# A change to a kernel

A Trainium2 kernel in raw Bass. Each change is traced through the code before it is run; then its result is given, and at the end why.

## The inputs

From the reference program:

~~~python
D_MODEL = 1024
BATCH = 1
SEQ = 512
DEPTH = 2
DEC_BATCH = 8
DEC_SEQ = 4
PAST_LEN = 4096
PAGE_SIZE = 128
N_MIXERS = 2
N_LRU = (DEPTH + 1) // 2
N_GDN = DEPTH // 2
CONV_W = 4
LRU_WIDTH = D_MODEL
LRU_BLOCKS = 4
LRU_BW = LRU_WIDTH // LRU_BLOCKS
LRU_C = 8.0
GDN_HEADS = 8
GDN_DK = 128
GDN_DV = 128
GDN_QK = GDN_HEADS * GDN_DK
GDN_VW = GDN_HEADS * GDN_DV
GDN_CONV_DIM = 2 * GDN_QK + GDN_VW
GDN_IN_DIM = GDN_CONV_DIM + GDN_VW + 2 * GDN_HEADS
GDN_CHUNK = 64
MEM_LEN = 256
XA_HEADS = 4
XA_HD = D_MODEL // XA_HEADS
D_FF = 3 * D_MODEL
N_EXPERTS = 8
TOP_K = 2
D_FF_EXPERT = D_FF // 2
DN_ALPHA = (2 * DEPTH) ** 0.25
DN_BETA = (8 * DEPTH) ** -0.25
LN_EPS = 1e-5
RMS_EPS = 1e-6
kernel_name = "hybrid_rglru_gdn_memxattn_decode_step"
~~~

The reference program's inputs, by name, type and shape:

~~~text
x_prompt: float32 [1, 512, 1024]
x_sample: float32 [8, 4, 1024]
mem_prompt: float32 [1, 256, 1024]
state_lru_h: float32 [1, 8, 1024]
state_lru_conv: float32 [1, 8, 3, 1024]
state_gdn_s: float32 [1, 8, 8, 128, 128]
state_gdn_conv: float32 [1, 8, 3, 3072]
cache_mem_k: float32 [2, 8, 256, 4, 256]
cache_mem_v: float32 [2, 8, 256, 4, 256]
ln_g: float32 [2, 3, 1024]
ln_b: float32 [2, 3, 1024]
xa_wq: float32 [2, 1024, 1024]
xa_wk: float32 [2, 1024, 1024]
xa_wv: float32 [2, 1024, 1024]
xa_wo: float32 [2, 1024, 1024]
lru_w_in: float32 [1, 1024, 2048]
lru_conv_w: float32 [1, 4, 1024]
lru_conv_b: float32 [1, 1024]
lru_gate_w: float32 [1, 4, 256, 512]
lru_gate_b: float32 [1, 4, 512]
lru_lambda: float32 [1, 1024]
lru_w_out: float32 [1, 1024, 1024]
gdn_w_in: float32 [1, 1024, 4112]
gdn_conv_w: float32 [1, 4, 3072]
gdn_a_log: float32 [1, 8]
gdn_dt_bias: float32 [1, 8]
gdn_norm_g: float32 [1, 128]
gdn_w_out: float32 [1, 1024, 1024]
ffn_w_gu: float32 [1, 1024, 6144]
ffn_w_down: float32 [1, 3072, 1024]
moe_router: float32 [1, 1024, 8]
moe_w_gu: float32 [1, 8, 1024, 3072]
moe_w_down: float32 [1, 8, 1536, 1024]
~~~

## The kernel

This version passes the check below. Parts that the changes do not touch are left out, as marked.

~~~python
import concourse.bass as bass
from concourse import mybir
from contextlib import ExitStack
P = 128
D, KT = 1024, 8
TP, NB, TS = 512, 8, 4
NS = NB * TS
T = TP + NS
HT = T // 2
CW, HIST = 4, 3
EXTP = HIST + TP
SEG = HIST + TS
EXT = EXTP + NB * SEG
CONV = EXT - HIST
NL, NLN = 2, 6
XH, XD, MEM, MT = 4, 256, 256, 2
GH, C, NC = 8, 128, 4
# ... lines 18 to 24 stand in the diff
CAPS = (208, 192, 168, 160, 144, 136, 128, 128)
CMAX = max(CAPS)
BASE = tuple(sum(CAPS[:r]) for r in range(8))
# ... lines 28 to 34 left out
RING, PAIRS = 3, NB
SLOTS = 16 + 8 + 4 * 8 + HALVES * 36 + GH * 4 + 8 + 4 * 8 + NE * 36
# ... lines 37 to 45 left out
_COLS = [("lcw", 8 * 4), ("lcb", 8), ("lgb", 16), ("lam", 8), ("h0", 64), ("lhist", 192),
         ("lng", 48), ("lnb", 48), ("gcw", 96), ("ng", 1), ("router", 64), ("wba", 128),
         ("dtb", 1), ("alog", 1), ("eps5", 1), ("eps6", 1), ("iota", 8)]
# ... lines 49 to 53 left out
_TABS = [("ident", 128), ("ones", 128), ("mincl", 128), ("levels", LEVELS * 128), ("smincl", 32), ("smask", NB)]
# ... lines 55 to 59 left out
class Serial:
    def __init__(self, eng, sem):
        self.eng, self.sem, self.base, self.k, self.total = eng, sem, 0, 0, 0
    def __call__(self, ins, sem=None, val=None):
        if sem is None:
# ... lines 65 to 71 left out
def repeat(eng, n, body, chain=None, inner=None):
    if chain is None:
        body(0)
        if n > 1:
            with eng.Fori(1, n) as i:
                body(i)
        return
    start, before = chain.base + chain.k, chain.total
    chain.base, chain.k = start, 0
    body(0)
    length = chain.total - before
    if inner is not None:
        eng.sem_inc(inner, 1)
    if n > 1:
        with eng.Fori(1, n) as i:
            chain.base, chain.k = start + i * length, 0
            body(i)
    chain.base, chain.k, chain.total = start + n * length, 0, before + n * length
def ge(eng, sem, val):
    if isinstance(val, int) and val <= 0:
        return
    eng.wait_ge(sem, val)
def trunk(nc, I, O):
    F, R = mybir.dt.float32, mybir.dt.float32r
    ALU, ACT, AX = mybir.AluOpType, mybir.ActivationFunctionType, mybir.AxisListType
    MUL, ADD, SUB = ALU.mult, ALU.add, ALU.subtract
    ds = bass.ds
    with ExitStack() as ctx:
        def sb(name, shape, dt=F):
            return ctx.enter_context(nc.sbuf_tensor(name, shape, dt))
        def sem(name):
            return ctx.enter_context(nc.semaphore(name))
# ... lines 104 to 106 left out
        xh = sb("xh", [P, KT, T], R)
        xl = sb("xl", [P, KT, T], R)
# ... lines 109 to 118 left out
        lnsq = sb("lnsq", [P, 2, T])
        lnr = sb("lnr", [P, T])
        ps = ctx.enter_context(nc.psum_tensor("ps", [P, 8, 512], F))
# ... lines 122 to 140 left out
        def pc(name, a=0, b=None):
            lo, hi = PO[name]
            return par[:, lo + a:(hi if b is None else lo + b)]
        def tc(name, a=0, b=None):
            lo, hi = TO[name]
            return tab[:, lo + a:(hi if b is None else lo + b)]
        ident, ones = tc("ident"), tc("ones")
        def pair(i):
            return ps[:, 2 * i:2 * i + 2, 0:HT]
        def two(v):
            return v.rearrange("p (h c) -> p h c", h=2)
# ... lines 152 to 161 left out
        lru_ext, lru_conv = sem("lru_ext"), sem("lru_conv")
        lru_gate_full, lru_gate_ev = sem("lru_gate_full"), sem("lru_gate_ev")
        lru_gelu, lru_act, lru_dve, lru_y, lru_yh = (sem("lru_gelu"), sem("lru_act"), sem("lru_dve"),
# ... lines 165 to 171 stand in the diff
        mem_in, kv_ev = sem("mem_in"), sem("kv_ev")
        q_ev, c_in, c_used = sem("q_ev"), [sem(f"c_in{i}") for i in range(RING)], sem("c_used")
        ss_pe, ss_act, ss_dve = sem("ss_pe"), sem("ss_act"), sem("ss_dve")
# ... lines 175 to 180 left out
        f_silu, f_h, f_hh, f_hl, f_y = sem("f_silu"), sem("f_h"), sem("f_hh"), sem("f_hl"), sem("f_y")
# ... lines 182 to 236 left out
        S_MOE = S_O[1] + 8
# ... lines 238 to 244 left out
        def landed(l, i):
            per = (PAIRS - i % RING + RING - 1) // RING
# ... lines 247 to 321 left out
        def _(sp):
# ... lines 323 to 364 left out
            for r in range(NE):
                e = sp.value_load(R_ki[0:1, r:r + 1], min_val=0, max_val=NE - 1)
                for q in range(36):
                    slot = S_MOE + 36 * r + q
                    j = slot % RAW
                    sp.wait_ge(w_used, slot + 1 - RAW)
# ... lines 371 to 374 left out
        def _(pool):
            nc.gpsimd.memset(flat(lnsq)[:, 0:D], 0.0).then_inc(zeroed, 1)
# ... lines 377 to 444 left out
        def _(pe):
            mm = nc.tensor.matmul
            def lin_steps(slot, direct, par_, i, ah, al, fresh=None, per=6, signals=(ln_xh, ln_xl)):
                pe.wait_ge(w_split, slot + (1 - direct))
                c = 0
                for n, (w, a) in enumerate(((wh, ah), (wl, ah), (wh, al))):
                    for k in range(KT):
                        if fresh is not None and n != 1:
                            pe.wait_ge(signals[n // 2], fresh + k + 1)
                        for h in range(2):
                            last = mm(ps[:, 2 * i + h, 0:HT], w[:, par_, k, :], a[:, k, h * HT:(h + 1) * HT],
                                      start=(n == 0 and k == 0), stop=(n == 2 and k == KT - 1))
                            c += 1
                            if c == 6 * KT:
                                last.then_inc(w_used, 1)
                            if c % per == 0:
                                yield
            def lin_tile(*args, **more):
# ... lines 463 to 488 stand in the diff
                for t in range(lo, hi):
                    if l == 0 and 8 <= t < 12 and t % 4 < 2:
                        pe.wait_ge(lru_gelu, 2 + t % 4 + 1)
                    elif l == 0 and t >= 12 and t % 4 < 2:
                        pe.wait_ge(lru_gelu, 6 + t % 4 + 1)
                    elif t >= 2:
                        pe.wait_ge(kv_ev, 16 * l + t - 1)
                    slot = kv_at(l, t)
                    pe.wait_ge(w_in[slot % RAW], 16 * (slot // RAW + 1))
                    b, q = 2 * (t % 2), slot % RAW
                    if t < 8:
                        for k in range(KT):
                            last = mm(ps[:, b, 0:MEM], raw[:, q, k, :], A_mem[:, k, :], start=(k == 0), stop=(k == KT - 1))
                    else:
                        for mt in range(MT):
                            for k in range(KT):
                                last = mm(ps[:, b, mt * P:(mt + 1) * P], A_mem[:, k, mt * P:(mt + 1) * P], raw[:, q, k, :],
                                          start=(k == 0), stop=(k == KT - 1))
                    last.then_inc(w_used, 1)
            def attention(l):
                linear(S_Q[l], (20, 32)[l], xh, xl, q_ev, 8 * l, fresh=KT * 3 * l)
                pe.wait_ge(q_ev, 8 * (l + 1))
                def scores(i):
                    pe.wait_ge(c_in[i % RING], 16 * landed(l, i))
                    for b in range(2):
                        for kk in range(2):
                            for h in range(XH):
                                last = mm(ps[h * NS:(h + 1) * NS, 2, 0:MEM], A_diag[:, 2 * h + kk, 2 * i + b, :],
# ... lines 517 to 519 left out
                def values(i):
                    pe.wait_ge(c_in[i % RING], 16 * landed(l, i))
                    for b in range(2):
                        for mt in range(MT):
                            for h in range(XH):
                                last = mm(ps[h * NS:(h + 1) * NS, 2, 0:XD], A_diag[:, mt * XH + h, 2 * (i - 4) + b, :],
                                          A_ring[i % RING][:, b, mt * D + h * XD:mt * D + (h + 1) * XD],
# ... lines 527 to 539 left out
                for h in range(XH):
# ... lines 541 to 570 left out
                    for dt in range(2):
                        for mt in range(MT):
                            last = mm(ps[:, dt, :], A_v[:, mt, (2 * h + dt) * P:(2 * h + dt + 1) * P], A_pt[:, mt, :],
# ... lines 574 to 581 left out
                pe.wait_ge(pa_ol, XH * (l + 1))
                linear(S_O[l], (20, 32)[l], xh, xl, z_ready, KT * (2 * l + 1))
            def experts(n, slot, direct, e0, first_ln):
# ... lines 585 to 595 stand in the diff
                        up(0)
                        with pe.Fori(1, FT // 2) as g:
                            up(g)
                    else:
                        with pe.Fori(0, FT // 2) as g:
                            up(g)
                    pe.wait_ge(f_hl, e12 + FT)
                    def down(g):
                        for q in range(4 * FT):
                            d, f = divmod(q, FT)
                            s, k = divmod(q, KT)
                            if k == 0:
                                pe.wait_ge(w_split, e36 + g * 6 + (24 + s + 1 - direct))
                            if f == 0:
                                ge(pe, f_y, e8 + g * 4 + (d - 3))
                            w_parts = ((wh, hh), (wh, hl), (wl, hh))
                            for m, (w, a) in enumerate(w_parts):
                                for h in range(2):
                                    last = mm(ps[:, 2 * d + h, 0:HT], w[:, s % 2, k, :], a[:, f, h * HT:(h + 1) * HT],
                                              start=(f == 0 and m == 0), stop=(f == FT - 1 and m == 2))
                            if k == KT - 1:
                                last.then_inc(w_used, 1)
                    pe.sem_inc(passed, 1)
                    if isinstance(e, int) and e + e0 == 0:
                        down(0)
                        down(1)
                    else:
                        with pe.Fori(0, 2) as g:
                            down(g)
                repeat(pe, n, one)
            def project(h, per=6, fresh=None):
                for j in range(4):
                    if j:
                        pe.wait_ge(d_ext, 3 * h + j)
                    else:
                        ge(pe, d_z, h)
                    yield from lin_steps(S_GDN + 4 * h + j, 32, j % 2, 0, xh, xl, per=per, fresh=None if j else fresh)
            def lru_rec(b):
                for j in range(2):
                    if b % 2 == 0:
                        pe.wait_ge(kv_ev, 2 * b + 7 + j)
# ... lines 637 to 669 left out
            pe.wait_ge(kv_ev, 16)
# ... lines 671 to 676 left out
            pe.wait_ge(f_y, KT * HALVES)
# ... lines 678 to 681 left out
            for k in range(KT):
                pe.wait_ge(ln_x, KT * 2 + k + 1)
# ... lines 684 to 839 left out
            def fill(n):
                for _ in range(n):
                    next(following, None)
# ... lines 843 to 855 left out
            linear(S_GOUT, 32, hh, hl, z_ready, KT * 2)
            layer_norm(3)
            attention(1)
            layer_norm(4)
            def turn_tokens(lo, hi):
                for i in range(lo, hi):
# ... lines 862 to 868 left out
            for k in range(KT):
                pe.wait_ge(ln_x, KT * 4 + k + 1)
                for tt in range(NT):
                    n = P if tt < NC else NS
                    last = mm(ps[0:n, tt, 0:NE], x[:, k, tt * P:tt * P + n], pc("router", 8 * k, 8 * k + 8),
                              start=(k == 0), stop=(k == KT - 1))
                if k == KT - 1:
                    last.then_inc(r_pe, 1)
                if k == 3:
                    turn_tokens(0, EARLY)
            pe.wait_ge(r_dve, LOADED)
            turn_tokens(EARLY, EARLY + 4)
            pe.wait_ge(r_act, TRIANGLE)
            pe.wait_ge(r_dve, CHOSEN)
            mm(ps[:, 4, 0:(NT + 1) * 8], M_tri, R_sel.rearrange("p a b -> p (a b)"), start=True, stop=False)
            mm(ps[:, 4, 0:(NT + 1) * 8], ones, R_cum.rearrange("p a b -> p (a b)"), start=False, stop=True).then_inc(r_pe, 1)
# ... lines 885 to 907 left out
            def expert(r):
                c, e12, e36 = CAPS[r], r * FT, S_MOE + r * 36
                pe.wait_ge(m_xe, KT // 2 * (r + 1))
                for q in range(24):
                    slot, g, j = e36 + q, q // 4, q % 4
                    if j % 2 == 0:
                        ge(pe, m_h, e12 + g * 2 + (j // 2 - 1))
                    pe.wait_ge(w_in[slot % RAW], 16 * (slot // RAW + 1))
                    for k in range(KT):
                        last = mm(ps[:, j // 2, (j % 2) * c:(j % 2 + 1) * c], raw[:, slot % RAW, k, :], M_x[:, r % 2, k, 0:c],
# ... lines 918 to 923 left out
                pe.wait_ge(m_h, e12 + FT)
                for q in range(KT * FT):
                    d, f = divmod(q, FT)
                    slot, k = e36 + 24 + q // KT, q % KT
                    if k == 0:
                        pe.wait_ge(w_in[slot % RAW], 16 * (slot // RAW + 1))
                    if f == 0 and d >= 2:
                        pe.wait_ge(m_yt, r * KT + (d - 1))
                    last = mm(ps[:, 2 + d % 2, 0:c], raw[:, slot % RAW, k, :], M_h[:, f, 0:c],
# ... lines 933 to 939 left out
            with pe.If(over > 0):
                pe.wait_ge(r_dve, GATES)
                for tt in range(NC):
                    nc.tensor.transpose(ps[0:NE, 5, tt * P:(tt + 1) * P], R_gp[:, tt, :], ident)
                nc.tensor.transpose(ps[0:NE, 6, 0:NS], R_gp[0:NS, NC, :], ident[0:NS, 0:NS]).then_inc(r_pe, 1)
# ... lines 945 to 951 stand in the diff
                    expert(r)
                turn(NE - 1, KT - 1)
# ... lines 954 to 966 left out
        def _(act):
# ... lines 968 to 976 left out
            def kv(l, t):
                act.wait_ge(w_used, kv_at(l, t) + 1)
                if l == 1 and t < 4:
                    s(A(A_st[:, t, :], ps[:, 2 * (t % 2), 0:MEM], ACT.Copy), kv_ev, 16 * l + t + 1)
                elif t < 8:
                    s(A(A_k[:, t, :], ps[:, 2 * (t % 2), 0:MEM], ACT.Copy), kv_ev, 16 * l + t + 1)
                else:
                    s(A(A_v[:, :, (t - 8) * P:(t - 7) * P], ps[:, 2 * (t % 2), 0:MEM].rearrange("p (a b) -> p a b", b=P),
                        ACT.Copy), kv_ev, 16 * l + t + 1)
            kv(0, 0)
            kv(0, 1)
            gate_weights(0)
            act.wait_ge(ld_x, 16)
            for k in range(KT):
                s(A(xh[:, k, :], x[:, k, :], ACT.Copy), x_split_h, k + 1)
                if k in (1, 5):
                    kv(0, 2 + k // 4)
            for t in range(4, 8):
                kv(0, t)
            act.wait_ge(zeroed, 1)
            for i in range(ZEROS):
                n = min(P, ROWS - i * P)
# ... lines 999 to 1029 stand in the diff
                act.dma_start(O["mem_k"][l], A_k).then_inc(out_done, 16)
                act.dma_start(O["mem_v"][l], A_v).then_inc(out_done, 16)
            def piece(l, i):
                act.dma_start(A_ring[i], I["cache"][l, 2 * i:2 * i + 2].rearrange("i p c -> p i c")).then_inc(c_in[i], 16)
            def attention(l):
                for t in range(8):
                    act.wait_ge(w_used, S_Q[l] + t + 1)
                    s(A(two(A_q[:, t, :]), pair(t % 2), ACT.Copy, scale=XD ** -0.5), q_ev, 8 * l + t + 1)
                def weigh(h):
                    n = XH * l + h
                    act.wait_ge(pa_max, n + 1)
                    for tt in range(4):
                        s(A(A_p[:, tt, :], ps[:, 4 + tt // 2, (tt % 2) * MEM:(tt % 2 + 1) * MEM], ACT.Exp,
                            bias=A_nm[:, tt:tt + 1], accum_out=A_rs[:, tt:tt + 1]), pa_exp, 4 * n + tt + 1)
                weigh(0)
                for h in range(XH):
# ... lines 1046 to 1050 left out
                    if h == 1:
                        act.wait_ge(ss_dve, 4 * l + S_MAX)
                        s(A(A_sp, ps[:, 2, 0:MEM], ACT.Exp, bias=A_snm, accum_out=A_srs), ss_act, 4 * l + S_EXP)
# ... lines 1054 to 1059 left out
                    s(A(xh[:, 2 * h:2 * h + 2, 0:TP], ps[:, 0:2, :], ACT.Copy), pa_oh, n + 1)
# ... lines 1061 to 1063 left out
            def experts(n, slot, e0, gated):
                def one(e):
                    e36, e12 = e * 36 + slot, (e + e0) * FT
                    def up(g):
                        for j in range(2):
                            act.wait_ge(w_used, e36 + g * 4 + (2 * j + 1))
                            ge(act, f_h, e12 + g * 2 + (j - 1))
                            s(A(two(F_s[:, j, :]), pair(2 * j), ACT.Silu), f_silu, e12 + g * 2 + (j + 1))
                            act.wait_ge(f_h, e12 + g * 2 + (j + 1))
                            s(A(hh[:, ds(g * 2 + j, 1), :], F_h[:, j:j + 1, :], ACT.Copy), f_hh, e12 + g * 2 + (j + 1))
                    repeat(act, FT // 2, up, s, passed)
# ... lines 1075 to 1101 left out
            def decays(b):
                for j in range(2):
                    act.wait_ge(lru_dve, 6 * b + j + 1)
                    s(A(L_a[:, j, :], L_r[:, j, :], ACT.Exp, scale=-1.0))
# ... lines 1106 to 1114 left out
            for b in range(BLK - 1):
# ... lines 1116 to 1123 left out
                if b == 0:
                    for t in range(8, 12):
                        kv(0, t)
# ... lines 1127 to 1129 left out
            kv(0, 12)
            root(b, 0)
            root(b, 1)
            kv(0, 13)
            high_part(b, 0)
            kv(0, 14)
            high_part(b, 1)
            kv(0, 15)
            kv_out(0)
            act.wait_ge(lru_y, 8)
# ... lines 1140 to 1157 stand in the diff
            s(A(two(B_r[1])[0:GH], pair(2)[0:GH], ACT.Sigmoid), b_act, BETA)
            act.wait_ge(b_dve, ARGUMENT)
            s(A(B_r[5][0:GH, :], B_r[5][0:GH, :], ACT.Exp, scale=-1.0))
            s(A(B_r[9][0:GH, 0:1], pc("alog")[0:GH, :], ACT.Exp), b_act, RATE)
            def ext(h, j):
                act.wait_ge(w_used, S_GDN + 4 * h + j + 1)
                ge(act, d_conv, 3 * (h - 1) + j + 1)
                s(A(G_ext[:, j, HIST:HIST + HT], ps[:, 0, 0:HT], ACT.Copy))
                s(A(G_ext[:, j, HIST + HT:HIST + TP], ps[:, 1, 0:TP - HT], ACT.Copy))
                s(A(G_ext[:, j, EXTP:EXT].rearrange("p (a b) -> p a b", b=SEG)[:, :, HIST:SEG],
                    ps[:, 1, TP - HT:HT].rearrange("p (a b) -> p a b", b=TS), ACT.Copy), d_ext, 3 * h + j + 1)
            def conv_state(h):
                ge(act, d_cso, 16 * h)
# ... lines 1171 to 1175 left out
            def gate_z(h):
                act.wait_ge(w_used, S_GDN + 4 * h + 4)
                ge(act, d_on, h - 2)
                s(A(two(G_z[h % 3]), pair(0), ACT.Silu), d_z, h + 1)
            def rows(h):
                ge(act, d_at, h)
                for r, dst in enumerate((G_gc, G_be)):
                    act.dma_start(dst, I["scratch"][r, h:h + 1, :].to_broadcast((P, T))).then_inc(d_row, 16)
            def history(h):
                ge(act, d_conv, 3 * (h - 1) + 1)
                act.dma_start(G_hist, I["gdn_hist"][h].rearrange("p (a b) -> p a b", a=3)).then_inc(d_hist, 16)
            def silu(h, j):
                act.wait_ge(d_conv, 3 * h + j + 1)
                s(A(G_qkv[h % 2][:, j, :], G_qkv[h % 2][:, j, :], ACT.Silu), d_silu, 3 * h + j + 1)
                if j < 2:
                    ge(act, d_qk, 2 * (h - 1) + j + 1)
                    s(A(G_rs[:, j, :], G_qkv[h % 2][:, j, :], ACT.Square), d_sq, 2 * h + j + 1)
            def log_length(h, j):
                act.wait_ge(d_ss, 2 * h + j + 1)
                s(A(two(G_rs[:, j, :]), pair(1), ACT.Ln, bias=pc("eps6")), d_log, 2 * h + j + 1)
# ... lines 1196 to 1253 left out
            def head(h):
# ... lines 1255 to 1277 left out
                act.preload_act_table_set("silu_and_others")
# ... lines 1279 to 1287 left out
                s(A(G_swt, ps[:, 5, 0:NS], ACT.Copy, scale=-1.0))
                s(A(G_wt, ps[:, 4, :].rearrange("p (a b) -> p a b", b=P), ACT.Copy, scale=-1.0), d_wte, h + 1)
# ... lines 1290 to 1308 left out
            out_scale(GH - 1)
            out_high(GH - 1)
            act.wait_ge(d_cso, 16 * GH)
# ... lines 1312 to 1324 stand in the diff
                w = P if tt < NC else NS
                act.wait_ge(t_tr, i + 1)
                s(A(T_x[0:w, tt, 512 * hf:512 * hf + 512], ps[0:w, TBANK[i], :], ACT.Copy), t_h, i + 1)
            act.wait_ge(r_dve, DIFFERENCE)
            s(A(R_w[:, :, 0:1], R_w[:, :, 0:1], ACT.Exp), r_act, EXPONENT)
# ... lines 1330 to 1343 left out
            def expert(r):
                c, e12, e36 = CAPS[r], r * FT, S_MOE + r * 36
                for f in range(FT):
                    act.wait_ge(w_used, e36 + 2 * f + 2)
                    ge(act, m_h, e12 + f - 1)
                    s(A(M_s[:, f % 2, 0:c], ps[:, f % 2, 0:c], ACT.Silu), m_silu, e12 + f + 1)
# ... lines 1350 to 1355 left out
            def columns(tt):
                n = P if tt < NC else NS
                for hf in range(2):
                    act.wait_ge(c_tr, 2 * tt + hf + 1)
                    for i in range(4):
                        k = 4 * hf + i
                        s(A(x[:, k, tt * P:tt * P + n], ps[:, 2 * (tt % 2) + hf, i * P:i * P + n], ACT.Identity,
                            bias=pc("lnb", 40 + k, 41 + k), scale=pc("lng", 40 + k, 41 + k)),
                          *((c_ev, 2 * tt + hf + 1) if i == 3 else ()))
                act.dma_start(O["y"][:, :, tt * P:tt * P + n], x[:, :, tt * P:tt * P + n]).then_inc(out_done, 16)
            with act.If(over > 0):
                for k in range(KT):
                    s(A(xh[:, k, :], x[:, k, :], ACT.Copy), ln_xh, KT * (NLN - 2) + k + 1)
# ... lines 1369 to 1371 left out
                def gate_row(e, first):
                    if not first:
                        act.wait_ge(f_h, (e + HALVES) * FT)
                    act.dma_start(F_g, I["scratch"][0, ds(e, 1), :].to_broadcast((P, T))).then_inc(g_in, 16)
                def one(e):
                    gate_row(e, isinstance(e, int))
                    e36, e12 = e * 36 + S_MOE, (e + HALVES) * FT
                    def up(g):
                        for j in range(2):
                            act.wait_ge(w_used, e36 + g * 4 + (2 * j + 1))
                            ge(act, f_h, e12 + g * 2 + (j - 1))
                            s(A(two(F_s[:, j, :]), pair(2 * j), ACT.Silu), f_silu, e12 + g * 2 + (j + 1))
                            act.wait_ge(f_h, e12 + g * 2 + (j + 1))
# ... lines 1385 to 1391 stand in the diff
                for r in range(NE):
                    expert(r)
                act.preload_act_table_set("natural_log_exp_and_others")
                for tt in range(NT):
                    n = P if tt < NC else NS
                    act.wait_ge(c_stat, tt + 1)
                    s(A(C_rs[0:n, tt, :], C_mv[0:n, tt, 1:2], ACT.Ln, bias=pc("eps5")[0:n, :]))
                    s(A(C_rs[0:n, tt, :], C_rs[0:n, tt, :], ACT.Exp, scale=-0.5), c_rstd, tt + 1)
# ... lines 1400 to 1404 left out
        def _(dve):
            V = nc.vector
            s = Serial(dve, dve_chain)
            def split_low(dst, src, hi, sm, val):
                s(V.tensor_tensor(dst, src, hi.bitcast(F), SUB), sm, val)
            for k in range(KT):
                dve.wait_ge(x_split_h, k + 1)
                split_low(xl[:, k, :], x[:, k, :], xh[:, k, :], x_split_l, k + 1)
# ... lines 1413 to 1432 stand in the diff
                    if n == 3:
                        s(V.tensor_tensor(x[:, t, :], xh[:, t, :].bitcast(F), xl[:, t, :].bitcast(F), ADD))
                    dve.wait_ge(w_used, slot + t + 1)
# ... lines 1436 to 1441 stand in the diff
                s(V.tensor_copy(own, A_q[:, :, TP:T].rearrange("p g (b c) -> p g b c", c=TS)), ss_dve, 4 * l + S_QUERY)
                def largest(h):
                    n = XH * l + h
# ... lines 1445 to 1448 left out
                for h in range(XH):
# ... lines 1450 to 1461 left out
                    if h == 3:
                        dve.wait_ge(ss_act, 4 * l + S_HIGH)
                        s(V.tensor_tensor(low, crossed, high.bitcast(F), SUB), ss_dve, 4 * l + S_LOW)
                    dve.wait_ge(pa_oh, n + 1)
                    s(V.tensor_tensor(xl[:, 2 * h:2 * h + 2, 0:TP], ps[:, 0:2, :], xh[:, 2 * h:2 * h + 2, 0:TP].bitcast(F), SUB),
                      pa_ol, n + 1)
            def experts(n, slot, e0, gated, n_ln):
                def one(e):
                    e36, e12, e8 = e * 36 + slot, (e + e0) * FT, (e + e0) * KT
                    if gated:
                        dve.wait_ge(g_in, e * 16 + 16)
                    def up(g):
                        for j in range(2):
                            dve.wait_ge(w_used, e36 + g * 4 + (2 * j + 2))
                            dve.wait_ge(f_silu, e12 + g * 2 + (j + 1))
                            if gated:
                                s(V.tensor_tensor(F_s[:, j, :], F_s[:, j, :], F_g, MUL))
                            s(V.tensor_tensor(two(F_h[:, j, :]), two(F_s[:, j, :]), pair(2 * j + 1), MUL), f_h, e12 + g * 2 + (j + 1))
                            dve.wait_ge(f_hh, e12 + g * 2 + (j + 1))
                            split_low(hl[:, ds(g * 2 + j, 1), :], F_h[:, j:j + 1, :], hh[:, ds(g * 2 + j, 1), :],
                                      f_hl, e12 + g * 2 + (j + 1))
                    repeat(dve, FT // 2, up, s, passed)
                    first = isinstance(e, int) and e == 0
                    for d in range(KT):
# ... lines 1486 to 1494 stand in the diff
                s(V.tensor_tensor(t0, t0, e, MUL))
                s(V.tensor_tensor(t1, t0, t0, MUL))
                s(V.tensor_scalar(t2, t1, 1.0 / 17, None, MUL))
                for m in range(7, 0, -1):
                    s(V.scalar_tensor_tensor(t2, t2, 1.0 / (2 * m + 1), t1, ADD, MUL))
                s(V.scalar_tensor_tensor(t2, t2, 1.0, t0, ADD, MUL))
                s(V.tensor_scalar(t2, t2, 2.0, None, MUL))
            sp0 = [L_sp[:, i, :] for i in range(6)]
            s(V.scalar_tensor_tensor(sp0[0], pc("lam"), -1.0, pc("lam"), MUL, ALU.max), lru_sp, 1)
            dve.wait_ge(lru_sp, 2)
            log1p_half(sp0[1], sp0[2], sp0[3], sp0[4])
            s(V.tensor_scalar(sp0[0], pc("lam"), -1.0, 0.0, MUL, ALU.max))
            s(V.tensor_tensor(sp0[0], sp0[0], sp0[4], ADD))
            s(V.tensor_scalar(sp0[0], sp0[0], LRU_C, None, MUL))
            s(V.memset(L_ext[:, :, 0:HIST], 0.0))
            lcw = pc("lcw").rearrange("p (a b) -> p a b", b=CW)
            lcb = pc("lcb").rearrange("p (a b) -> p a b", b=1)
            h0v = pc("h0").rearrange("p (a b) -> p a b", b=NB)
            lhv = pc("lhist").rearrange("p (a b) -> p a b", b=NB * HIST)
            def conv(ext, acc, out, w, bias, taps=range(CW), done=()):
                if 0 in taps and bias is None:
                    s(V.tensor_scalar(acc, ext[:, 0:CONV], w(0), None, MUL))
                elif 0 in taps:
                    s(V.tensor_scalar(acc, ext[:, 0:CONV], w(0), bias, MUL, ADD))
                for j in (1, 2):
                    if j in taps:
                        s(V.scalar_tensor_tensor(acc, ext[:, j:j + CONV], w(j), acc, MUL, ADD))
                if 3 in taps:
                    s(V.scalar_tensor_tensor(out[:, 0:TP], ext[:, 3:3 + TP], w(3), acc[:, 0:TP], MUL, ADD))
# ... lines 1524 to 1526 left out
                    s(V.scalar_tensor_tensor(o7, seg[:, 0:NB - 1, :], w(3), a7, MUL, ADD))
                    s(V.scalar_tensor_tensor(out[:, T - TS:T], ext[:, EXT - TS:EXT], w(3), acc[:, CONV - TS:CONV], MUL, ADD),
# ... lines 1529 to 1806 left out
            for m, src in ((0, R_g), (1, R_o)):
                s(V.tensor_tensor(R_tmp, R_sl, src, MUL))
                s(V.tensor_reduce(R_at[:, m, :], R_tmp, AX.X, ADD))
            s(V.tensor_copy(R_slot, R_at), r_dve, SLOTTED)
            dve.wait_ge(r_act, EXPONENT)
            s(V.tensor_scalar(R_w[:, :, 1:2], R_w[:, :, 0:1], 1.0, None, ADD))
# ... lines 1813 to 1821 left out
            def expert(r):
                c, e12 = CAPS[r], r * FT
                for f in range(FT):
                    dve.wait_ge(m_silu, e12 + f + 1)
                    s(V.tensor_tensor(M_h[:, f, 0:c], M_s[:, f % 2, 0:c], ps[:, f % 2, c:2 * c], MUL), m_h, e12 + f + 1)
# ... lines 1827 to 1831 left out
            with dve.If(over > 0):
                for k in range(KT):
                    dve.wait_ge(ln_xh, KT * (NLN - 2) + k + 1)
                    split_low(xl[:, k, :], x[:, k, :], xh[:, k, :], ln_xl, KT * (NLN - 2) + k + 1)
                for m, dst in ((0, R_g), (1, R_o)):
                    s(V.tensor_tensor(dst, dst, R_w[:, :, 1 - m:2 - m].to_broadcast((P, NT, NE)), MUL))
                s(V.tensor_tensor(R_g, R_g, R_o, ADD))
# ... lines 1839 to 1841 left out
                                      R_g[:, tt, :].unsqueeze(1).to_broadcast((P, NE, NE)), MUL))
                s(V.tensor_reduce(R_gp, R_mix.rearrange("p t (r e) -> p t r e", e=NE), AX.X, ADD), r_dve, GATES)
                dve.wait_ge(r_pe, TURNED)
# ... lines 1845 to 1851 stand in the diff
                    expert(r)
                    if r == 0:
                        dve.wait_ge(m_sent, 16 * 2 * NT)
# ... lines 1855 to 1858 left out
                def statistics(tt):
# ... lines 1860 to 1862 left out
                    for m in range(2):
                        s(V.scalar_tensor_tensor(z, Y_in[tt][m][0:n, :], R_w[0:n, tt, 1 - m:2 - m], z, MUL, ADD))
# ... lines 1865 to 1867 left out
                def normalise(tt):
                    n = P if tt < NC else NS
                    dve.wait_ge(c_rstd, tt + 1)
                    s(V.tensor_scalar(T_x[0:n, tt, :], T_x[0:n, tt, :], C_mv[0:n, tt, 0:1], C_rs[0:n, tt, :], SUB, MUL),
# ... lines 1872 to 1977 left out
~~~

## The check

Each version is built for the chip and then run in the instruction-level simulator with its race detector on. The run must end, and the outputs must be finite and agree with the reference within bounds. A version can fail by a data race, a semaphore race, a deadlock, NaN or inf, wrong values, a read of memory that it has not written, or a refusal by the build. The simulator fills memory that was never written with NaN and refuses most reads of bytes that still belong to an earlier tile.

## Change 1, to the kernel above

~~~diff
--- before.py
+++ after.py
@@ -18,7 +18,7 @@
 NT = NC + 1
 NE, FF, FT = 8, 1536, 12
 HALVES = 2
-KV1_AT = {0: (0, 2, 4), 1: (4, 7, 12), 2: (12, 14, 16)}
+KV1_AT = {0: (0, 4), 1: (4, 12), 2: (12, 16)}
 LEVELS = 7
 SLEVELS = 2
 CAP = 192
@@ -165,7 +165,7 @@
                                                      sem("lru_y"), sem("lru_yh"))
         lru_sp, lru_cst = sem("lru_sp"), sem("lru_cst")
         z_ready = sem("z_ready")
-        z_sum = sem("z_sum")
+        z_sum, z_pw, z_acc, z_sq, z_var, z_mean = sem("z_sum"), sem("z_pw"), sem("z_acc"), sem("z_sq"), sem("z_var"), sem("z_mean")
         ln_sum, ln_d, ln_sq, ln_var, ln_std, ln_n, ln_x, ln_xh, ln_xl = (
             sem("ln_sum"), sem("ln_d"), sem("ln_sq"), sem("ln_var"), sem("ln_std"), sem("ln_n"),
             sem("ln_x"), sem("ln_xh"), sem("ln_xl"))
@@ -463,26 +463,48 @@
                 for _ in lin_steps(*args, **more):
                     pass
             def linear(slot, direct, ah, al, freed, base, fresh=None):
-                for s in range(8):
+                if fresh is not None:
+                    pairs = [lin_steps(slot + s, direct, s, s, ah, al, fresh=fresh, per=2 * KT) for s in range(2)]
+                    for steps in pairs:
+                        next(steps)
+                        next(steps)
+                    for steps in pairs:
+                        for _ in steps:
+                            pass
+                for s in range(0 if fresh is None else 2, 8):
                     if s >= 2:
                         pe.wait_ge(freed, base + s - 1)
-                    lin_tile(slot + s, direct, s % 2, s % 2, ah, al, fresh=fresh if s == 0 else None)
+                    lin_tile(slot + s, direct, s % 2, s % 2, ah, al)
             def layer_norm(n):
+                if n in KV1_AT:
+                    lo, hi = KV1_AT[n]
+                    if n == 2:
+                        pe.wait_ge(f_y, KT * (HALVES - 1) + 5)
+                    else:
+                        pe.wait_ge(z_ready, KT * n + 7)
+                    kv(1, lo, lo + 1)
                 pe.wait_ge(z_sum, n + 1)
                 for h in range(2):
                     last = mm(ps[:, 4 + h, 0:HT], ones, lnsq[:, 0, h * HT:(h + 1) * HT], start=True, stop=True)
                 last.then_inc(ln_sum, 1)
+                pe.wait_ge(z_sq, n + 1)
+                for h in range(2):
+                    last = mm(ps[:, 6 + h, 0:HT], ones, lnsq[:, 1, h * HT:(h + 1) * HT], start=True, stop=True)
+                last.then_inc(ln_var, 1)
                 if n in KV1_AT:
-                    kv(1, KV1_AT[n][0], KV1_AT[n][1])
+                    kv(1, lo + 1, hi)
+                    pe.wait_ge(kv_ev, 16 + hi)
+            def last_norm(n):
+                pe.wait_ge(z_sum, n + 1)
+                for h in range(2):
+                    last = mm(ps[:, 4 + h, 0:HT], ones, lnsq[:, 0, h * HT:(h + 1) * HT], start=True, stop=True)
+                last.then_inc(ln_sum, 1)
                 for k in range(KT):
-                    pe.wait_ge(ln_sq, n * KT + k + 1)
+                    pe.wait_ge(ln_sq, k + 1)
                     for h in range(2):
                         last = mm(ps[:, 6 + h, 0:HT], ones, lnsq[:, k % 2, h * HT:(h + 1) * HT],
                                   start=(k == 0), stop=(k == KT - 1))
                     last.then_inc(ln_var, 1)
-                if n in KV1_AT:
-                    kv(1, KV1_AT[n][1], KV1_AT[n][2])
-                    pe.wait_ge(kv_ev, 16 + KV1_AT[n][2])
             def kv(l, lo, hi):
                 if lo == 0:
                     pe.wait_ge(mem_in, 16)
@@ -585,11 +607,21 @@
                 def one(e):
                     e36, e12, e8 = e * 36 + slot, (e + e0) * FT, (e + e0) * KT
                     def up(g):
-                        for j in range(4):
+                        opening = isinstance(g, int) and isinstance(e, int) and e == 0
+                        if opening:
+                            ge(pe, f_h, e12 - 1)
+                            pairs = [lin_steps(e36 + j, direct, j, j, xh, xl, fresh=KT * (first_ln - 1), per=2 * KT)
+                                     for j in range(2)]
+                            for steps in pairs:
+                                next(steps)
+                                next(steps)
+                            for steps in pairs:
+                                for _ in steps:
+                                    pass
+                        for j in range(2 if opening else 0, 4):
                             if j % 2 == 0:
                                 ge(pe, f_h, e12 + g * 2 + (j // 2 - 1))
-                            lin_tile(e36 + g * 4 + j, direct, j % 2, j, xh, xl,
-                                     fresh=KT * (first_ln - 1) if j == 0 and isinstance(g, int) and isinstance(e, int) else None)
+                            lin_tile(e36 + g * 4 + j, direct, j % 2, j, xh, xl)
                     ge(pe, f_y, e8)
                     pe.sem_inc(passed, 1)
                     if isinstance(e, int) and e == 0:
@@ -945,7 +977,7 @@
                 pe.wait_ge(r_row, 2)
                 experts(NE, S_MOE, 32, HALVES, 5)
                 pe.wait_ge(f_y, KT * (HALVES + NE))
-                layer_norm(5)
+                last_norm(5)
             with pe.Else():
                 expert_rows(0)
                 for r in range(NE):
@@ -999,31 +1031,56 @@
                 act.dma_start(rows_x[i * P:i * P + n, :], flat(lnsq)[0:n, 0:D]).then_inc(zero_st, 16)
             act.wait_ge(ld_par, 16)
             act.wait_ge(ld_tab, 16)
+            def squares(n):
+                act.preload_act_table_set("natural_log_exp_and_others")
+                for t in range(KT):
+                    if n == 2:
+                        act.wait_ge(f_y, KT * (HALVES - 1) + t + 1)
+                    else:
+                        act.wait_ge(z_ready, KT * (n - (n > 2)) + t + 1)
+                    if t >= 2:
+                        act.wait_ge(z_acc, (KT - 1) * n + t - 1)
+                    s(A(lnr[:, :] if t else lnsq[:, 1, :], x[:, t, :], ACT.Square), z_pw, KT * n + t + 1)
+            def upper(n, k):
+                act.wait_ge(ln_n, n * KT + k + 1)
+                s(A(xh[:, k, :], x[:, k, :], ACT.Identity, bias=pc("lnb", n * 8 + k, n * 8 + k + 1),
+                    scale=pc("lng", n * 8 + k, n * 8 + k + 1)), ln_xh, n * KT + k + 1)
+            def result(n, k):
+                act.wait_ge(ln_n, n * KT + k + 1)
+                s(A(x[:, k, :], x[:, k, :], ACT.Identity, bias=pc("lnb", n * 8 + k, n * 8 + k + 1),
+                    scale=pc("lng", n * 8 + k, n * 8 + k + 1)), ln_x, n * KT + k + 1)
             def layer_norm(n):
-                lo, mid, hi = KV1_AT[n] if n in KV1_AT else (0, 0, 0)
+                lo, hi = KV1_AT[n] if n in KV1_AT else (0, 0)
+                act.wait_ge(ln_sum, n + 1)
+                s(A(two(lnsq[:, 0, :]), pair(2), ACT.Square, scale=D ** -0.5), z_mean, n + 1)
+                if lo < hi:
+                    kv(1, lo)
+                act.wait_ge(z_var, n + 1)
+                s(A(lnr[:, :], lnr[:, :], ACT.Ln, bias=pc("eps5"), scale=1.0 / D))
+                s(A(lnr[:, :], lnr[:, :], ACT.Exp, scale=-0.5), ln_std, n + 1)
+                if n == 4:
+                    for k in range(KT):
+                        result(n, k)
+                    return
+                for k in range(KT):
+                    upper(n, k)
+                    if lo + 1 + k < hi:
+                        kv(1, lo + 1 + k)
+                for k in range(KT):
+                    result(n, k)
+            def last_norm(n):
                 act.preload_act_table_set("natural_log_exp_and_others")
                 for k in range(KT):
-                    act.wait_ge(ln_d, n * KT + k + 1)
+                    act.wait_ge(ln_d, k + 1)
                     if k >= 2:
-                        act.wait_ge(ln_var, n * KT + k - 1)
-                    s(A(lnsq[:, k % 2, :], x[:, k, :], ACT.Square), ln_sq, n * KT + k + 1)
-                    if k < mid - lo:
-                        kv(1, lo + k)
-                act.wait_ge(ln_var, n * KT + KT)
+                        act.wait_ge(ln_var, n + k - 1)
+                    s(A(lnsq[:, k % 2, :], x[:, k, :], ACT.Square), ln_sq, k + 1)
+                act.wait_ge(ln_var, n + KT)
                 s(A(two(lnr[:, :]), pair(3), ACT.Ln, bias=pc("eps5"), scale=1.0 / D))
                 s(A(lnr[:, :], lnr[:, :], ACT.Exp, scale=-0.5), ln_std, n + 1)
-                if n < NLN - 2:
-                    for k in range(KT):
-                        act.wait_ge(ln_n, n * KT + k + 1)
-                        s(A(xh[:, k, :], x[:, k, :], ACT.Identity, bias=pc("lnb", n * 8 + k, n * 8 + k + 1),
-                            scale=pc("lng", n * 8 + k, n * 8 + k + 1)), ln_xh, n * KT + k + 1)
                 for k in range(KT):
-                    act.wait_ge(ln_n, n * KT + k + 1)
-                    s(A(x[:, k, :], x[:, k, :], ACT.Identity, bias=pc("lnb", n * 8 + k, n * 8 + k + 1),
-                        scale=pc("lng", n * 8 + k, n * 8 + k + 1)), ln_x, n * KT + k + 1)
-                    if k < hi - mid:
-                        kv(1, mid + k)
-                    if n == NLN - 1 and k >= KT - NT:
+                    result(n, k)
+                    if k >= KT - NT:
                         k0 = 0 if k == KT - NT else k
                         act.dma_start(O["y"][:, k0:k + 1, :], x[:, k0:k + 1, :]).then_inc(out_done, 16)
             def kv_out(l):
@@ -1140,18 +1197,21 @@
             act.dma_start(O["lru_conv"], L_cst).then_inc(out_done, 16)
             act.dma_start(O["lru_h"], L_hst).then_inc(out_done, 16)
             piece(0, 0)
+            squares(0)
+            layer_norm(0)
             act.wait_ge(w_used, S_LOUT + 8)
             piece(0, 1)
             piece(0, 2)
-            layer_norm(0)
             act.dma_start(O["mem_k"][1][:, 0:4, :], A_st).then_inc(out_done, 16)
             act.wait_ge(out_done, 80)
             attention(0)
+            squares(1)
             layer_norm(1)
             act.dma_start(O["mem_k"][1][:, 4:8, :], A_k[:, 4:8, :]).then_inc(out_done, 16)
             act.dma_start(O["mem_v"][1][:, :, 0:D // 2], A_v[:, :, 0:D // 2]).then_inc(out_done, 16)
             act.wait_ge(out_done, 112)
             experts(HALVES, S_FFN, 0, False)
+            squares(2)
             layer_norm(2)
             act.dma_start(O["mem_v"][1][:, :, D // 2:D], A_v[:, :, D // 2:D]).then_inc(out_done, 16)
             act.wait_ge(b_pe, 1)
@@ -1312,13 +1372,15 @@
             act.wait_ge(d_sout, 32 * GH)
             act.dma_start(A_k, O["mem_k"][1]).then_inc(mem_in, 16)
             act.dma_start(A_v, O["mem_v"][1]).then_inc(mem_in, 16)
+            squares(3)
+            layer_norm(3)
             act.wait_ge(w_used, S_GOUT + 8)
             for i in range(RING):
                 piece(1, i)
-            layer_norm(3)
             attention(1)
             act.wait_ge(out_done, 128)
             s(A(M_tri, tc("mincl"), ACT.Exp), r_act, TRIANGLE)
+            squares(4)
             layer_norm(4)
             for i in range(2 * NT):
                 hf, tt = divmod(i, NT)
@@ -1385,7 +1447,7 @@
                             s(A(hh[:, ds(g * 2 + j, 1), :], F_h[:, j:j + 1, :], ACT.Copy), f_hh, e12 + g * 2 + (j + 1))
                     repeat(act, FT // 2, up, s, passed)
                 repeat(act, NE, one, s)
-                layer_norm(5)
+                last_norm(5)
             with act.Else():
                 s = Serial(act, act_chain2)
                 expert_rows(0)
@@ -1413,20 +1475,41 @@
             dve.wait_ge(ld_par, 16)
             dve.wait_ge(ld_tab, 16)
             def layer_norm(n):
+                def centre(k):
+                    s(V.scalar_tensor_tensor(two(x[:, k, :]), pair(2), -1.0 / D, two(x[:, k, :]), MUL, ADD))
+                dve.wait_ge(z_mean, n + 1)
+                centre(0)
+                dve.wait_ge(ln_var, n + 1)
+                s(V.tensor_tensor(two(lnr[:, :]), pair(3), two(lnsq[:, 0, :]), SUB))
+                s(V.tensor_scalar(lnr[:, :], lnr[:, :], 0.0, None, ALU.max), z_var, n + 1)
+                centre(1)
+                dve.wait_ge(ln_std, n + 1)
+                for k in range(KT):
+                    if k >= 2:
+                        centre(k)
+                    s(V.tensor_tensor(x[:, k, :], x[:, k, :], lnr[:, :], MUL), ln_n, n * KT + k + 1)
+                if n < 4:
+                    for k in range(KT):
+                        dve.wait_ge(ln_x, n * KT + k + 1)
+                        split_low(xl[:, k, :], x[:, k, :], xh[:, k, :], ln_xl, n * KT + k + 1)
+            def last_norm(n):
+                for k in range(KT):
+                    add_tile(k, n)
                 dve.wait_ge(ln_sum, n + 1)
                 for k in range(KT):
-                    s(V.scalar_tensor_tensor(two(x[:, k, :]), pair(2), -1.0 / D, two(x[:, k, :]), MUL, ADD), ln_d, n * KT + k + 1)
+                    s(V.scalar_tensor_tensor(two(x[:, k, :]), pair(2), -1.0 / D, two(x[:, k, :]), MUL, ADD), ln_d, k + 1)
                 dve.wait_ge(ln_std, n + 1)
                 for k in range(KT):
                     s(V.tensor_tensor(x[:, k, :], x[:, k, :], lnr[:, :], MUL), ln_n, n * KT + k + 1)
-                if n < NLN - 2:
-                    for k in range(KT):
-                        dve.wait_ge(ln_x, n * KT + k + 1)
-                        split_low(xl[:, k, :], x[:, k, :], xh[:, k, :], ln_xl, n * KT + k + 1)
             def add_tile(t, n):
                 if t:
                     s(V.tensor_tensor(lnsq[:, 0, :], x[:, 0, :] if t == 1 else lnsq[:, 0, :], x[:, t, :], ADD),
                       *((z_sum, n + 1) if t == KT - 1 else ()))
+            def add_square(t, n):
+                if t:
+                    dve.wait_ge(z_pw, KT * n + t + 1)
+                    add = V.tensor_tensor(lnsq[:, 1, :], lnsq[:, 1, :], lnr[:, :], ADD)
+                    s(add, *((z_acc, (KT - 1) * n + t) if t < KT - 1 else (z_sq, n + 1)))
             def residual(slot, n):
                 done = (0, 1, 1, 2, 3)[n]
                 for t in range(8):
@@ -1436,6 +1519,7 @@
                     s(V.scalar_tensor_tensor(two(x[:, t, :]), two(x[:, t, :]), ALPHA, pair(t % 2), MUL, ADD),
                       z_ready, done * KT + t + 1)
                     add_tile(t, n)
+                    add_square(t, n)
             def attention(l):
                 s(V.memset(A_own, 0.0))
                 dve.wait_ge(q_ev, 8 * (l + 1))
@@ -1486,9 +1570,14 @@
                         dve.wait_ge(w_used, e36 + (24 + ((d + 1) * FT + KT - 1) // KT))
                         s(V.scalar_tensor_tensor(two(x[:, d, :]), two(x[:, d, :]), ALPHA if first else 1.0, pair(d % 4), MUL, ADD),
                           f_y, e8 + (d + 1))
-                repeat(dve, n, one, s)
-                for k in range(KT):
-                    add_tile(k, n_ln)
+                        if isinstance(e, int) and e + 1 == n:
+                            add_tile(d, n_ln)
+                            add_square(d, n_ln)
+                if gated:
+                    repeat(dve, n, one, s)
+                else:
+                    for e in range(n):
+                        one(e)
             def log1p_half(e, t0, t1, t2):
                 s(V.tensor_scalar(t0, e, 2.0, None, ADD))
                 s(V.reciprocal(t0, t0))
@@ -1845,7 +1934,7 @@
                 s(V.tensor_copy(R_row[0:NE, 0:TP], ps[0:NE, 5, :]), r_row, 1)
                 s(V.tensor_copy(R_row[0:NE, TP:T], ps[0:NE, 6, 0:NS]), r_row, 2)
                 experts(NE, S_MOE, HALVES, True, 5)
-                layer_norm(5)
+                last_norm(5)
             with dve.Else():
                 s = Serial(dve, dve_chain2)
                 for r in range(NE):
~~~

### Trace

1. The diff, in order.
 - `KV1_AT` becomes two-element tuples.
 - New semaphores `z_pw`, `z_acc`, `z_sq`, `z_var`, `z_mean`.
 - PE `linear` interleaves its first two weight tiles. PE `layer_norm` does one sum matmul (banks 4, 5) and one square-sum matmul (banks 6, 7), with `kv` (banks 0, 2) around them. `last_norm` keeps the old form for n=5.
 - PE `experts.up` interleaves its opening pair.
 - ACT gains `squares`, `upper`, `result`, a new `layer_norm`, and `last_norm` (`lnsq`, `lnr`, `x`, `xh`).
 - ACT calls: `squares(n)` precedes `layer_norm(n)`, and the `piece` calls move.
 - DVE: new `layer_norm`, `last_norm` and `add_square`, with accumulation in `lnsq[:, 1, :]`. The FFN expert loop is unrolled.

2. `KV1_AT`. The covered ranges stay 0–4, 4–12, 12–16. Every printed use now takes two fields. `kv_at` and the loader are left out, so whether they index a third field cannot be seen.

3. PE `linear`, `fresh` path. `per=2 * KT` is 16, and each pass n has 8·2 = 16 matmuls, so two `next` calls finish n=0 and n=1. Could the two generators share storage? They use par 0 with pair 0 and par 1 with pair 1, so banks 0,1 and 2,3 and separate `wh`/`wl` halves. `c == 6 * KT` is 48, the last matmul, so `w_used` rises for tile 0 and then tile 1, in order. Tile s=2 still waits `freed, base + 1`. Nothing is wrong here. The `experts` opening pair has the same shape, with j=0,1 on pairs 0,1.

4. PE `layer_norm(0)` against the residual's banks. `kv(1, 0, 1)` writes bank 0, last read by the residual at t=6, whose increment makes `z_ready` 7. The wait is `KT * 0 + 7`. For n=1 the wait is 15, and the residual's done=1 gives 8+7. For n=2, `f_y` 8+5 is d=4, the last user of pair 0. Bank 2 is written only after `z_sum`, which follows t=7. The lines close this bank question.

5. First norm by hand, n=0. ACT `squares(0)` waits `z_ready` 1, 2, … and writes t=0 to `lnsq[:, 1, :]`, t=1 to `lnr`. At t=2 it waits `z_acc >= 0 + 1`. DVE at t=1 waits `z_pw >= 2`, adds `lnr`, and raises `z_acc` to 1. At t=3 the need is 2, and t=2 on DVE supplies it. At t=7 the need is 6, and DVE's t=6 supplies 6. DVE's t=7 goes to `z_sq`. The first norm therefore gets through.

6. Rest of n=0. PE reads `lnsq[:, 0, :]` and raises `ln_sum`; ACT waits that and overwrites slot 0 with the squared mean, then raises `z_mean`. PE waits `z_sq` before reading slot 1. DVE reads banks 4,5 only after ACT's read has completed (`z_mean`), and banks 6,7 after `ln_var`. DVE's write of `lnr` follows its own final add of `lnr`. Could `centre(0)` overwrite `x[:, 0, :]` before ACT squared it? `z_mean` comes after all eight squares on ACT, through `z_pw`. Each VectorE subtraction has one PSUM input, which the Trainium skill permits. ACT's `kv(1, 1..3)` in the `upper` loop feeds PE's `kv_ev` waits of 17 and 18 and then 20, with no circle.

7. `lnsq` is also the source of the zero-row DMAs (`rows_x` from `flat(lnsq)`). ACT now writes slot 1 earlier than before, after `z_ready` 1. The wait on `zero_st` is not among the printed lines, so the order against those reads cannot be settled. The verdict does not rest on it.

8. Does `z_acc` keep its base from one norm to the next? The increment is `*((z_acc, (KT - 1) * n + t) if t < KT - 1 else (z_sq, n + 1))`, guarded by `if t:`. So t runs 1, 2, 3, 4, 5, 6 for `z_acc`: six increments per norm. The base used is `(KT - 1) * n` = 7n, with KT = 8. The name is new, so no left-out line, none of which the diff changes, can add the seventh.

9. Is an increment worth 1? The body of `Serial.__call__` is left out, but every use numbers consecutive increments by one: `z_pw` with `KT * n + t + 1`, `z_sum` with `n + 1`, `f_y` with `e8 + (d + 1)`. Each has as many increments as its step. Only `z_acc` has a base of 7 over six increments.

10. Second norm by hand. After n=0, `z_acc` is 6. ACT `squares(1)`: t=0 waits `z_ready >= 9`, and `z_pw` becomes 9. At t=1 it writes `lnr`, and `z_pw` becomes 10. At t=2 it executes `act.wait_ge(z_acc, (KT - 1) * n + t - 1)`, which is 7 + 1 = 8. DVE `add_square(1, 1)` waits `z_pw >= 8 + 1 + 1 = 10`, which is met, and raises `z_acc` to 7. If `Serial` also waits for the value passed, DVE itself stops for 8. If it does not, DVE goes to t=2, where `dve.wait_ge(z_pw, 11)` needs ACT's third square. ACT is held at `z_acc >= 8` with the count at 7.

11. Could anything else release it? `z_acc` has no other incrementer; the only later one is DVE's `add_square(2, 1)`, behind `z_pw >= 11`. ACT's queue is in order, so nothing after t=2 issues. PE then stands at `z_sum >= 2`, or earlier once the residual stops. This is a closed circle on every schedule.

12. Remaining places, briefly. `squares(3)` and `squares(4)` use `n - (n > 2)`, giving 2 and 3, matching `done = (0, 1, 1, 2, 3)`. `last_norm` counts `ln_d` and `ln_sq` from zero, right because no other norm now raises them; `ln_var` starts at 5 there, and `n + k - 1` agrees. The unrolled FFN gives integer e, so `e + 1 == n` picks the second half. None of these is reached.

13. Weighing. The `zero_st` order is unseen and unproved. The `z_acc` shortfall is certain on every schedule and falls in the second norm, after attention(0). The forecast is a hang with ACT waiting for `z_acc` 8 at a count of 7 while DVE waits for `z_pw` 11 or for its own 8.

Verdict before the run: it deadlocks (chance of passing: 3 in 100).

### Result

The version deadlocked.

~~~text
DeadlockException: Deadlock detected!
simulate(): machine quiescent with 9 timeline(s) still parked — deadlock:
  Core 0: DVE waits for an instruction of its own.
  The program has branches, so an instruction said to be still to come may never run.
  Core 0: DVE is stuck at I-21716 (EventSemaphore, just before kernel.py:1519): z_acc (Sem131) is 7 and must be >= 8. DVE I-21722 (TensorTensor, kernel.py:1511) would add 1, but comes 4 instructions after this wait, on the same engine; 22 more instructions would add to it.
  Core 0: ACT is stuck at I-18366 (EventSemaphore, just before kernel.py:1043): z_ready (Sem128) is 10 and must be >= 11. DVE I-21717 (TensorScalarPtr, kernel.py:1519) would add 1, but comes 1 instruction after I-21716, where DVE is stuck; 21 more instructions would add to it.
  Core 0: PL is stuck at I-3269 (TensorTensor, kernel.py:386): w_used (Sem105) is 56 and must be >= 57. PE I-6424 (Matmult, kernel.py:455) would add 1, but comes 48 instructions after I-6376, where PE is stuck; 413 more instructions would add to it.
  Core 0: PE is stuck at I-6376 (EventSemaphore, just before kernel.py:455): z_ready (Sem128) is 10 and must be >= 11. DVE I-21717 (TensorScalarPtr, kernel.py:1519) would add 1, but comes 1 instruction after I-21716, where DVE is stuck; 21 more instructions would add to it.
  Core 0: SP is stuck at I-20
~~~

## Trying a fix

Steps 8 and 10 found this: six `z_acc` raises per norm, numbered from base `(KT - 1) * n`. At n=1, DVE's first raise makes 7 but is numbered 8, its own stop; ACT and PE lack `z_ready` 11 behind it. Both printed uses need base `(KT - 2) * n`.

~~~diff
--- before.py
+++ after.py
@@ -1040,5 +1040,5 @@
                         act.wait_ge(z_ready, KT * (n - (n > 2)) + t + 1)
                     if t >= 2:
-                        act.wait_ge(z_acc, (KT - 1) * n + t - 1)
+                        act.wait_ge(z_acc, (KT - 2) * n + t - 1)
                     s(A(lnr[:, :] if t else lnsq[:, 1, :], x[:, t, :], ACT.Square), z_pw, KT * n + t + 1)
             def upper(n, k):
@@ -1510,5 +1510,5 @@
                     dve.wait_ge(z_pw, KT * n + t + 1)
                     add = V.tensor_tensor(lnsq[:, 1, :], lnsq[:, 1, :], lnr[:, :], ADD)
-                    s(add, *((z_acc, (KT - 1) * n + t) if t < KT - 1 else (z_sq, n + 1)))
+                    s(add, *((z_acc, (KT - 2) * n + t) if t < KT - 1 else (z_sq, n + 1)))
             def residual(slot, n):
                 done = (0, 1, 1, 2, 3)[n]
~~~

With six raises and a base of 6n, norm 1 numbers them 7 to 12, and norm 4 ends at 30, so DVE's own waits and ACT's reuse of `lnr` match the count. No buffer or order changes. The remaining risk is a later fault that the hang hid: the new bank order in norms 1 to 4, the unrolled FFN loop or `last_norm`. Their printed counts agree, so a pass is likely. Chance of passing: 82 in 100.

The patched version failed with a data race.

~~~text
PsumBankConflict: PSUM bank conflict (core 0): PE WRITE(ps) and the earlier DVE READ(ps) both use PSUM bank 4, partitions 0-31, and nothing orders them: the earlier instruction is DVE instruction #1214 and engine PE is only synchronized with DVE instructions through #1212. Two engines may not access one 2048-byte PSUM bank within the same 32-partition quadrant at the same time, reads included and whether or not their bytes overlap (here partitions 0-127 on DVE and 0-31 on PE): the bank is one single-ported RAM per partition and the hardware does not arbitrate. On trn2 the NEFF runs to completion and NRT reports TRAINIUM_NC_ERROR_TYPE_PSUM_COLLISION (NRT_EXEC_COMPLETED_WITH_ERR, code 1004), a colliding read can return corrupted data and a colliding Activation or DVE write is mostly dropped; measured for every pairing of a PE write, an Activation read or write and a DVE read or write in one block, clean across quadrants and across banks. Order the two with a semaphore wait, or put them on different banks. (neuron-cc's scheduler fences such pairs, in a pass concourse does not run; Tile 
~~~

### A second try, on top of the first

The first fault is gone; one that it hid now shows. The message, whose end is cut, sets a PE write to bank 4, partitions 0-31, against DVE #1214, PE being ordered only through #1212. Likely this is the router's tt=4 matmul, NS=32 partitions, after norm 4. DVE there runs multiply 0, multiply 1, `centre(2)`, which fits 1212, 1213, 1214. `result(4, 0)` follows `ln_n` 33 at once, and its `ln_x` 33 frees PE while six `centre` calls still read `pair(2)`. The change moved these reads past `ln_std`. Norm 2 is safe: its `result` calls follow every `upper`, hence `ln_n` 24. Linear and expert openings stay in banks 0 to 3 until `ln_xl` is full. PE needs `ln_n` 40, raised after `centre(7)`; waiting there keeps the DVE interleaving.

~~~diff
--- before.py
+++ after.py
@@ -899,4 +899,5 @@
                         last = nc.tensor.transpose(ps[0:w, TBANK[i], k * P:(k + 1) * P], x[:, 4 * hf + k, tt * P:tt * P + w], ident)
                     last.then_inc(t_tr, 1)
+            pe.wait_ge(ln_n, KT * 5)
             for k in range(KT):
                 pe.wait_ge(ln_x, KT * 4 + k + 1)
~~~

`ln_n` reaches 40 with the last multiply of norm 4, after every `centre` read of banks 4 and 5, so all router writes and token turns follow those reads. DVE needs only `ln_std` for that, which PE's earlier matmuls allow, so no circle forms. The next raise, 41, belongs to `last_norm` and needs a later PE matmul. Left-out code after the router, and the branch with `last_norm`, remain the risk. Chance of passing: 84 in 100.

The patched version passed the check.

The run confirms both patches in the simulator (it was not run on a chip). That the PE write of the message is the router's stays an inference from 32 partitions and the DVE order, though a wait placed there sufficed.

The wait cures the conflict. It orders slightly more than needed: multiply 7 and, for k=0, the tt=0 to 3 matmuls in banks 0 to 3 need not wait. No other printed place needs it.

## Why change 1 failed

First fault: a value passed to `Serial` must be the semaphore's true count, since its own engine may wait for it. `if t:` drops t = 0 and t = 7 goes to `z_sq`, so the base is 6n. The adds still to come confirm it: 1 + 22 = 23 = 30 - 7. `z_acc` is new, so nothing protected it before. The rule comes from the code's arithmetic, with the message showing DVE's own wait; the body of `Serial` is not printed. A chip would hang too (not run): the Trainium skill's page on debugging hangs lists unsatisfiable semaphore waits as a cause.

Second fault: a PE write to a PSUM bank needs an order against every access that another engine makes to the same bank and quadrant, here after DVE's reads, and a signal for tile k covers only what its engine had finished or waited for before raising it. The Trainium skill's page on PSUM gives the bank rule, which holds per 32-partition quadrant whichever columns are touched. Before the change, all eight subtractions stood in front of DVE's wait for `ln_std`, so the first `ln_n`, and with it the first `ln_x`, already implied them.

The trace in hindsight. Step 8 decided the deadlock: six increments against 7n.

Step 10 is false in "At t=2 it executes `act.wait_ge(z_acc, (KT - 1) * n + t - 1)`": `z_ready >= 11` stands first and is never met, the count being 10. Step 13 repeats this in "ACT waiting for `z_acc` 8 at a count of 7"; ACT waits for `z_ready`, and it is DVE that waits for `z_acc` 8. Step 11 is false in "the only later one is DVE's `add_square(2, 1)`": the message counts 1 + 22 adds still to come, all behind DVE's own wait. Step 10's branch "DVE itself stops for 8" is the one that happened; the `z_pw` 11 alternative did not.

Step 9 rested on the left-out `Serial` body; the message's "would add 1" settles it for `z_acc` and `z_ready`. The doubts in steps 2 and 7 about `kv_at` and `zero_st` rested on left-out lines; the patched version touches neither, and its run reported no fault there.

Step 6 asked what precedes DVE's reads of banks 4 and 5, but not which PE write comes next. It also credits `kv_ev` 17 to the `kv` calls in the `upper` loop: ACT's `kv(1, 0)`, which stands before that loop, raises 17, and the loop's calls raise 18 to 20. The absence of a circle there is unaffected. Step 12 passed over norm 4, whose early `return` skips the `upper` loop that orders norm 2's `ln_x` after every `centre`.

To carry over. When a new semaphore counts across repeated calls, count its increments per call after guards and redirected last trips, and compare that with the base multiplier; check the second call, since the first has a base of zero. When reads of a PSUM bank move later in a loop, check again each signal that lets another engine access that bank in the same quadrant.
